# A change to a kernel

A Trainium2 kernel in raw Bass. Each change is traced through the code before it is run; then its result is given, and at the end why.

## The inputs

From the reference program:

~~~python
D_MODEL = 1024
BATCH = 1
SEQ = 512
DEPTH = 1
D_MIX = D_MODEL
D_LRU = D_MIX // 2
D_CONV = D_MIX - D_LRU
LRU_HEADS = 8
LRU_HEAD_DIM = D_LRU // LRU_HEADS
LRU_CONV_WIDTH = 4
LRU_C = 8.0
LRU_A_MIN = 0.9
LRU_A_MAX = 0.999
CONV_GROUPS = 8
CONV_GROUP_DIM = D_CONV // CONV_GROUPS
CONF_KERNEL = 31
PEER_HEADS = 8
PEER_N_KEYS = 128
PEER_N_EXPERTS = PEER_N_KEYS ** 2
PEER_D_QUERY = 256
PEER_HALF = PEER_D_QUERY // 2
PEER_TOPK = 16
PEER_BLOCK = 128
EPS = 1e-6
DEPTH_2 = 2
N_A_LAYERS = DEPTH_2 // 2
N_B_LAYERS = DEPTH_2 - N_A_LAYERS
MEM_TOKENS = 256
D_FF = 2816
HEAD_DIM = 64
MEM_HEADS = 4
MEM_WIDTH = MEM_HEADS * HEAD_DIM
MLSTM_HEADS = 4
MLSTM_HEAD_DIM = 192
MLSTM_WIDTH = MLSTM_HEADS * MLSTM_HEAD_DIM
MLSTM_CHUNK = 128
CONV_WIDTH = 4
DILATED_GROUPS = ((128, 1), (512, 4), (2048, 16))
HEADS_PER_GROUP = 4
N_DIL_HEADS = HEADS_PER_GROUP * len(DILATED_GROUPS)
DIL_WIDTH = N_DIL_HEADS * HEAD_DIM
A_IN_WIDTH = 4 * MLSTM_WIDTH + 2 * MLSTM_HEADS + MEM_WIDTH
def setup_inputs(seed=0):
    out = dict(first_inputs(seed))
    for name, value in second_inputs(seed + 1).items():
        if name != "x":
            out[name + "_2"] = value
    return out
def setup_inputs(seed=0):
    import zlib
    import numpy as np
    out = dict(_drawn_inputs(seed))
    spreads = {}
    factors = {'lru_b_rg': 6.167,
     'lru_b_ig': 5.49,
     'beta_lru': 3.066,
     'beta_conv': 2.846,
     'ffn1_norm_2': 4.884,
     'ffn2_norm_2': 5.554,
     'mix_norm_2': 4.38,
     'mem_norm_2': 8.0,
     'mem_q_norm_2': 8.0,
     'mem_k_norm_2': 8.0,
     'a_h_norm_2': 5.69,
     'b_q_norm_2': 8.0,
     'kv_norm_2': 8.0,
     'kv_k_norm_2': 8.0,
     'rel_bias_2': 3.005}
    for name, (base, spread) in spreads.items():
        noise = np.random.default_rng([zlib.crc32(name.encode()), seed]).standard_normal(out[name].shape)
        drawn = base * np.exp(spread * noise) if base else spread * noise
        out[name] = __import__('jax').numpy.asarray(drawn.astype(out[name].dtype))
    for name, factor in factors.items():
        out[name] = (out[name] * factor).astype(out[name].dtype)
    return out
~~~

## The kernel

This version passes the check below. Parts that the changes do not touch are left out, as marked.

~~~python
import itertools
from contextlib import ExitStack
import concourse.bass as bass
import numpy as np
from concourse import mybir
FP = mybir.dt.float32
FR = mybir.dt.float32r
HF = mybir.dt.float16
U32 = mybir.dt.uint32
ALU = mybir.AluOpType
ACT = mybir.ActivationFunctionType
AX = mybir.AxisListType.X
P = 128
T = 512
D = 1024
DC = D // P
TT = T // P
# ... lines 18 to 21 left out
CONF_TAPS, CONF_LEFT = 31, 15
HEADS, KEYS, TOPK = 8, 128, 16
# ... lines 24 to 28 left out
MEM_T, MEM_HEADS, HD = 256, 4, 64
LAYERS = 2
ATT_SCALE = HD ** -0.5
# ... lines 32 to 35 left out
DIL_HEADS, DIL_PER_GROUP = 12, 4
DIL_W = DIL_HEADS * HD
DILATIONS = ((128, 1), (512, 4), (2048, 16))
BUCKETS, MAX_DISTANCE = 32, 2048
# ... lines 40 to 46 left out
SLOTS = 4
PANEL = DC * P
# ... lines 49 to 54 left out
    at = 0
# ... lines 56 to 65 left out
IDENT, ONES, BLOCK, COUNT = 0, P, 2 * P, 3 * P
CONST_COLUMNS = 4 * P
TOEP = T + P
class Machine:
    def __init__(self, nc, ctx):
        self.nc, self.ctx = nc, ctx
        self.x = self.tensor("residual", DC, T)
        self.n_hi = self.tensor("normed_high", DC, T, dt=FR)
        self.n_lo = self.tensor("normed_low", DC, T, dt=FR)
# ... lines 75 to 77 left out
        self.sum = self.tensor("residual_squares", T)
        self.square = self.tensor("square", 2, T)
        self.const = self.tensor("constants", CONST_COLUMNS)
        self.vec = self.tensor("vectors", VEC_COLUMNS)
        self.banks = ctx.enter_context(nc.psum_tensor("banks", [P, 8, T], FP))
        self.bank = [self.banks[:, b, :] for b in range(8)]
# ... lines 84 to 88 left out
        self.used = self.sem("panels_used")
# ... lines 90 to 92 left out
        self.bank_free = [self.sem(f"bank_free{b}") for b in range(SLOTS)]
        self.panels = 0
        self.fills = 0
        self.spaces = 0
        self.eps = EPS
        self.hidden = self.sem("hidden_ready")
        self.vector_order = Order(self.sem("vector_order"))
# ... lines 100 to 102 left out
    def sem(self, name):
        if name not in self.sems:
            self.sems[name] = self.ctx.enter_context(self.nc.semaphore(name))
            self.reached[name] = 0
        return self.sems[name]
    def v(self, name, column=0):
        at = VEC[name] + column
        return self.vec[:, at:at + 1]
class Space:
    def __init__(self, m, ctx, name, floats):
        self.m, self.floats, self.at = m, floats, 0
        m.spaces += 1
        self.region = m.tensor(f"{name}_space{m.spaces}", floats, ctx=ctx)
    def cut(self, at, *dims):
        n = int(np.prod(dims))
        assert at + n <= self.floats, (at, dims)
        flat = self.region[:, at:at + n]
        if len(dims) == 1:
            return flat
        if len(dims) == 2:
            return flat.rearrange("p (a b) -> p a b", a=dims[0])
        return flat.rearrange("p (a b c) -> p a b c", a=dims[0], b=dims[1])
    def take(self, *dims):
        view = self.cut(self.at, *dims)
        self.at += int(np.prod(dims))
        return view
class Scratch:
    def __init__(self, space, at):
        self.space, self.at = space, at
    def cut(self, at, *dims):
        return self.space.cut(self.at + at, *dims)
class Count:
    def __init__(self, m, name, total):
        self.sem, self.base = m.sem(name), m.reached[name] if name in m.reached else 0
        m.reached[name] = self.base + total
class Order:
    def __init__(self, sem):
        self.sem, self.n = sem, 0
    def step(self, eng, ins):
        ins.then_inc(self.sem, 1)
        self.n += 1
        eng.wait_ge(self.sem, self.n)
def low_count(p):
    return p + 1 + SLOTS
# ... lines 147 to 152 left out
def load_panel(m, sp, p, s, source, width=PANEL):
# ... lines 154 to 167 left out
def split_low(m, pool, n, widths=(PANEL,)):
    first = m.panels
    body = len(widths) * SLOTS if len(widths) > 1 else SLOTS
    with pool.Fori(0, n // body) as i:
        for k in range(body):
            s, width = k % SLOTS, widths[k % len(widths)]
            split_low_panel(m, pool, i * body + (first + k), s, width)
def split_low_panel(m, pool, p, s, width=PANEL):
    for ready, done, at in ((m.half_high, m.half_low, slice(0, HALF)), (m.high, m.low, slice(HALF, width))):
# ... lines 177 to 179 left out
def part_products(m, pe, at, out, s, chunks, hi, lo, first, last, ready=None):
# ... lines 181 to 195 left out
        ins = m.nc.tensor.matmul(out, w_lo, hi(c), start=False, stop=(last and c == chunks - 1))
# ... lines 197 to 199 left out
def n_hi(m, tokens=slice(0, T)):
    return lambda c: m.n_hi[:, c, tokens]
def n_lo(m, tokens=slice(0, T)):
    return lambda c: m.n_lo[:, c, tokens]
# ... lines 204 to 210 left out
def panel_products(m, pe, n, tokens=slice(0, T), source=None):
    first, fill0 = m.panels, m.fills // SLOTS
    width = tokens.stop - tokens.start
    hi, lo = source or (n_hi(m, tokens), n_lo(m, tokens))
    with pe.Fori(0, n // SLOTS) as i:
        for s in range(SLOTS):
            pe.wait_ge(m.bank_free[s], i + (fill0 + 1))
            part_products(m, pe, i * SLOTS + low_count(first + s), m.bank[s][:, 0:width], s, DC, hi, lo, True, True)\
                .then_inc(m.used, 1)
def add_squares(m, dve, c):
    x = m.x[:, c, :]
    sq = m.sum if c == 0 else m.square[:, c % 2, :]
# ... lines 223 to 245 left out
        def _(pe):
            pe.sem_inc(m.used, PARTS)
            pe.sem_inc(m.half_used, PARTS)
            pe.sem_inc(m.hidden, 2)
            for b in range(SLOTS):
                pe.sem_inc(m.bank_free[b], 1)
def rms(m, src, dst, gain, chunks, width, scratch=None, residual=False):
    nc = m.nc
    sums = 1 if residual else chunks
    squared = Count(m, "norm_squared", 0 if residual else chunks)
    summed = Count(m, "norm_summed", sums)
    rooted = Count(m, "norm_rooted", 1)
# ... lines 258 to 261 left out
        space = scratch or Space(m, ctx, "norm", 10 * width)
        sq, out = space.cut(0, 4, width), space.cut(0, 8, width)
        root, inv = space.cut(8 * width, width), space.cut(9 * width, width)
# ... lines 265 to 281 left out
            def _(pe):
                if residual:
                    nc.tensor.matmul(total[:, 0:width], m.const[:, ONES:ONES + P], m.sum[:, :],
                                     start=True, stop=True).then_inc(summed.sem, 1)
                for c in range(0 if residual else chunks):
                    pe.wait_ge(squared.sem, squared.base + c + 1)
                    nc.tensor.matmul(total[:, 0:width], m.const[:, ONES:ONES + P], sq[:, c % 4, :],
                                     start=(c == 0), stop=(c == chunks - 1)).then_inc(summed.sem, 1)
            @block.gpsimd
            def _(pool):
                if not callable(dst):
                    input_low(m, pool, nc.gpsimd, range(0, chunks, 2), lambda c: out[:, c, :], dst, high)
# ... lines 294 to 322 left out
    def __init__(self, m):
        self.m = m
        self.summed = Count(m, "scale_summed", 1)
        self.rooted = Count(m, "scale_rooted", 1)
# ... lines 327 to 340 left out
    def __init__(self, m, gain, hi, lo):
        self.m, self.gain, self.hi, self.lo = m, gain, hi, lo
        self.fresh = Count(m, "residual_fresh", DC)
        self.high = Count(m, "next_high", DC)
# ... lines 345 to 350 left out
    def split_low(self, dve, c):
        dve.wait_ge(self.high.sem, self.high.base + c + 1)
        self.m.nc.vector.scalar_tensor_tensor(out=self.lo(c), in0=self.m.x[:, c, :], scalar=self.gain(c),
                                              in1=self.hi(c).bitcast(FP), op0=ALU.mult, op1=ALU.subtract)
# ... lines 355 to 362 left out
    first, turn0 = m.panels, m.panels // SLOTS
    with nc.Block() as block:
        @block.sync
        def _(sp):
            weight_panels(m, sp, dram, DC, ahead)
        @block.gpsimd
        def _(pool):
            split_low(m, pool, DC)
        @block.scalar
        def _(act):
            for c in range(DC):
                split_next(m, act, turn0 + c // SLOTS, c % SLOTS)
                if then and c:
                    then.split_high(act, c - 1)
            if then:
                then.split_high(act, DC - 1)
        @block.tensor
        def _(pe):
            panel_products(m, pe, DC)
# ... lines 382 to 399 left out
        space = Space(m, ctx, "hybrid", 29904)
# ... lines 401 to 417 left out
def hybrid_branches(m, io, space, ahead, then):
    nc = m.nc
    C4 = LRU_C4
    take = space.take
# ... lines 422 to 435 left out
    sq = take(C4, T)
# ... lines 437 to 439 left out
    inv = decay
    part = root[:, C4:C4 + 2, :]
    V = m.v
# ... lines 443 to 445 left out
    IN, OUT = 4 * C4, DC
    first, out_first = m.panels, m.panels + 4 * C4
    fill0 = m.fills // SLOTS
# ... lines 449 to 452 left out
    side = m.sem("mix_side_loaded")
# ... lines 454 to 456 left out
    scale = RowScale(m)
# ... lines 458 to 469 left out
    squared = m.sem("gln_squared")
    summed = m.sem("gln_summed")
    rooted = m.sem("gln_rooted")
# ... lines 473 to 483 left out
        def _(sp):
            sp.dma_start(gate_w, io["lru_gates"]).then_inc(side, 16)
            weight_panels(m, sp, io["w_in"], IN, panels_ahead(io["w_out"]))
            m.panels += IN
            weight_panels(m, sp, io["w_out"], OUT, ahead)
            m.panels -= IN
            sp.wait_ge(side, 16)
        @block.gpsimd
        def _(pool):
            split_low(m, pool, IN)
            pool.wait_ge(loaded, 32)
            for k in range(PE_TAPS):
                if k >= DIAGS:
                    pool.wait_ge(diag_used, k - DIAGS + 1)
                nc.gpsimd.tensor_scalar(diag[:, k % DIAGS, :], m.const[:, IDENT:IDENT + P],
                                        V("conf_w", k), None, ALU.mult).then_inc(diag_ready, 1)
            m.panels += IN
            split_low(m, pool, OUT)
            m.panels -= IN
# ... lines 503 to 859 left out
GATHERED = 128
DENSE = T - GATHERED
COPIES = P // GATHERED
# ... lines 863 to 868 left out
ROWS = 4
# ... lines 870 to 872 left out
def panels_ahead(dram, at=0, widths=(PANEL,) * SLOTS):
# ... lines 874 to 881 left out
def route(m, io, found):
    nc = m.nc
    first = m.panels
    u_first = first + HP
    U = ROUTE_PANELS
    side = m.sem("route_keys_loaded")
    q_ready = m.sem("route_q_ready")
    s_done = m.sem("route_scores_done")
    scale = RowScale(m)
# ... lines 891 to 895 left out
    stored = [m.sem(f"parked_stored{s}") for s in range(SLOTS)]
    NEVER = -3.0e38
    with ExitStack() as ctx:
        space = Space(m, ctx, "route", 26112 - SLOTS * GATHERED)
        take = space.take
# ... lines 901 to 906 left out
        hot = s2.rearrange("p (h a) (b k) -> p (h a b) k", a=1, k=TOPK)
# ... lines 908 to 919 left out
            def _(sp):
                sp.dma_start(keys, io["keys"]).then_inc(side, 16)
                weight_panels(m, sp, io["w_q"], HP, panels_ahead(io["experts"]))
                with sp.Fori(0, U // SLOTS) as i:
                    for k in range(SLOTS):
                        load_panel(m, sp, i * SLOTS + (u_first + SLOTS + k), k, panel(io["experts"], i * SLOTS + SLOTS + k))
                        sp.wait_ge(activated, i * SLOTS + k + 1)
                        sp.dma_start(panel(io["parked"], i * SLOTS + k, DENSE), buffers[:, k, :]).then_inc(stored[k], 16)
                sp.wait_ge(side, 16)
            @block.gpsimd
            def _(pool):
                for k in range(SLOTS):
                    pool.sem_inc(stored[k], 16)
                split_low(m, pool, HP + U)
# ... lines 934 to 1037 left out
def spread_gates(m, io, found, picked):
    nc = m.nc
    first, turn0, fill0 = m.panels, m.panels // SLOTS, m.fills // SLOTS
    U0 = ROUTE_PANELS
    U = SPREAD_PANELS
# ... lines 1043 to 1048 left out
    stored = [m.sem(f"parked_stored{s}") for s in range(SLOTS)]
    rows_ready = m.sem("spread_rows_ready")
    done = m.sem("spread_products")
    evac = m.sem("spread_evacuated")
# ... lines 1053 to 1060 left out
    with ExitStack() as ctx:
        space = Space(m, ctx, "spread", 2 * KEYS * SPREAD_T + SLOTS * DENSE + TT * HEADS + KEYS)
# ... lines 1063 to 1079 left out
        with nc.Block() as block:
            @block.vector
            def _(dve):
# ... lines 1083 to 1090 left out
                own = found[0:GATHERED, 0, :]
# ... lines 1092 to 1102 left out
                value = m.bank[6][:, GATHERED:T]
# ... lines 1104 to 1124 left out
            def _(pool):
                for h in range(2):
                    pool.sem_inc(gate_stored[h], 16)
                split_low(m, pool, U)
# ... lines 1129 to 1223 left out
class Picked:
    def __init__(self, m, ctx):
        self.expert = m.tensor("picked_experts", PICKS, dt=U32, ctx=ctx)
        self.gate = m.tensor("picked_gates", PICKS, ctx=ctx)
# ... lines 1228 to 1240 left out
        self.copied = m.sem("picked_copied")
# ... lines 1242 to 1252 left out
def use_rows(m, dve, picked, step):
    for k in range(PICKS):
        halves = picked.rows[:, k % ROWS, :].rearrange("p (w a n) -> p w a n", w=2, a=2)
# ... lines 1256 to 1274 left out
def parked_experts(m, io, picked):
    nc = m.nc
    E = EXPERT_GROUP
    U = LATE_PANELS
    U0 = ROUTE_PANELS + SPREAD_PANELS
    u_first, u_turn = m.panels, (m.panels - U0) // SLOTS
    first, turn0, fill0 = m.panels + U, (m.panels + U) // SLOTS, (m.fills + U) // SLOTS
    N = PARKED * E
    activated = m.sem("parked_activated")
    stored = [m.sem(f"parked_stored{s}") for s in range(SLOTS)]
# ... lines 1285 to 1289 left out
    with ExitStack() as ctx:
        space = Space(m, ctx, "parked", 2 * E * DENSE + (2 + SLOTS) * DENSE)
        gates = space.take(DENSE // SPREAD_T, E * SPREAD_T)
        value = space.take(E, DENSE)
# ... lines 1294 to 1308 left out
        with nc.Block() as block:
            @block.sync
            def _(sp):
# ... lines 1312 to 1319 left out
                def load(g, c):
                    load_panel(m, sp, g * E + (first + SLOTS + c), c % SLOTS, panel(io["experts"], g * E + (N + SLOTS + c)))
                def group(g, ahead):
# ... lines 1323 to 1342 left out
            def _(pool):
                pool.wait_ge(picked.turned, 1)
                for k in range(U + N):
                    split_low_panel(m, pool, u_first + k, k % SLOTS)
                    fetch_rows(m, pool, io, picked, k)
            @block.scalar
            def _(act):
                for k in range(U):
                    activate(m, act, buffers, (u_first + k) // SLOTS, k % SLOTS, u_turn, activated, stored)
                    weigh_rows(m, act, picked, k)
                for k in range(N):
                    split_next(m, act, turn0 + k // SLOTS, k % SLOTS)
                    weigh_rows(m, act, picked, U + k)
            @block.tensor
            def _(pe):
# ... lines 1358 to 1363 left out
                def group(g, h):
# ... lines 1365 to 1374 left out
            def _(dve):
# ... lines 1376 to 1380 left out
                own = lambda part: part[:, :, 0:GATHERED].bitcast(FP).unsqueeze(2).to_broadcast([P, DC, COPIES, GATHERED])
# ... lines 1382 to 1406 left out
def experts(m, io, picked, ahead):
# ... lines 1408 to 1410 left out
    first, turn0, fill0 = m.panels, m.panels // SLOTS, m.fills // SLOTS
# ... lines 1412 to 1418 left out
    with ExitStack() as ctx:
        space = Space(m, ctx, "experts", E * DENSE + (SLOTS + 2) * DENSE)
# ... lines 1421 to 1429 left out
        squared = m.sem("expert_squared")
# ... lines 1431 to 1435 left out
        with nc.Block() as block:
# ... lines 1437 to 1457 left out
            def _(pool):
                for k in range(GROUPS * 2 * E):
                    split_low_panel(m, pool, first + k, k % SLOTS)
                    fetch_rows(m, pool, io, picked, step0 + k)
            @block.tensor
            def _(pe):
                def group(g, last):
# ... lines 1465 to 1574 left out
class NormedScale:
    def __init__(self, m):
        self.m = m
        self.summed = Count(m, "normed_summed", 2)
        self.outer = Count(m, "normed_outer", 1)
        self.rooted = Count(m, "normed_rooted", 2)
    def sums(self, pe):
        m = self.m
        for bank, total in ((m.bank[6], m.sum[:, :]), (m.bank[7], m.square[:, 0, :])):
# ... lines 1584 to 1593 left out
        m, vec, order = self.m, self.m.nc.vector, self.m.vector_order
# ... lines 1595 to 1597 left out
        vec.scalar_tensor_tensor(out=total, in0=m.bank[7][:, :], scalar=1.0 / D, in1=total, op0=ALU.mult, op1=ALU.add)\
# ... lines 1599 to 1606 left out
def swiglu(m, gate_w, up_w, down_w, ahead, source, scale=RowScale, then=None, in_place=False):
    nc = m.nc
    run = m.panels
    first, turn0, fill0 = m.panels, m.panels // SLOTS, m.fills // SLOTS
# ... lines 1611 to 1617 left out
    scale = scale and scale(m)
    stored = m.sem("result_stored")
    result = Count(m, "result_ready", 0 if then else DC)
    INSIDE = DC if in_place else 0
    with ExitStack() as ctx:
# ... lines 1623 to 1625 left out
        at = lambda t, f: t[:, bass.ds(f, 1), :].rearrange("p o t -> p (o t)")
        def place(f):
            return (m.n_hi[:, f, :], m.n_lo[:, f, :]) if f < INSIDE else (hi[:, f - INSIDE, :], lo[:, f - INSIDE, :])
        with nc.Block() as block:
# ... lines 1630 to 1646 left out
            def _(pool):
                split_low(m, pool, 2 * FC)
                m.panels += 2 * FC
                split_low(m, pool, DOWN, DOWN_WIDTHS)
                m.panels -= 2 * FC
# ... lines 1652 to 1685 left out
            def _(dve):
# ... lines 1687 to 1714 left out
                for c in range(DC):
                    dve.wait_ge(m.used, used_count(down + 3 * c + 2))
# ... lines 1717 to 1724 left out
                    dve.sem_inc(m.bank_free[c % 4], 1)
                    if then:
                        then.finish(dve, c)
    m.panels = down + DOWN
    m.fills += 2 * FC + DC
def head_rms(m, src, dst, gain, chunks, width, scratch):
    nc = m.nc
    sq = scratch.cut(0, 4, width)
    root = scratch.cut(4 * width, 4, width)
    squared = Count(m, "head_squared", chunks)
    summed = Count(m, "head_summed", chunks)
    rooted = Count(m, "head_rooted", chunks)
    scaled = Count(m, "head_scaled", chunks)
    with nc.Block() as block:
        @block.scalar
        def _(act):
            def roots(c):
                act.wait_ge(summed.sem, summed.base + c + 1)
                nc.scalar.activation(root[:, c % 4, :], m.bank[4 + c % 4][:, 0:width], ACT.Sqrt, bias=m.eps,
                                     scale=1.0 / HD).then_inc(rooted.sem, 1)
            for c in range(chunks):
                if c >= 4:
                    act.wait_ge(scaled.sem, scaled.base + c - 3)
                nc.scalar.activation(sq[:, c % 4, :], src(c), ACT.Square).then_inc(squared.sem, 1)
# ... lines 1749 to 1752 left out
        def _(pe):
            for c in range(chunks):
                pe.wait_ge(squared.sem, squared.base + c + 1)
                if c >= 4:
                    pe.wait_ge(rooted.sem, rooted.base + c - 3)
                nc.tensor.matmul(m.bank[4 + c % 4][:, 0:width], m.const[:, BLOCK:BLOCK + P], sq[:, c % 4, :],
                                 start=True, stop=True).then_inc(summed.sem, 1)
        @block.vector
        def _(dve):
            for c in range(chunks):
                dve.wait_ge(rooted.sem, rooted.base + c + 1)
                m.vector_order.step(dve, nc.vector.reciprocal(root[:, c % 4, :], root[:, c % 4, :]))
                nc.vector.scalar_tensor_tensor(out=dst(c), in0=src(c), scalar=gain(c), in1=root[:, c % 4, :],
                                               op0=ALU.mult, op1=ALU.mult).then_inc(scaled.sem, 1)
def memory_keys_values(m, io, contexts):
# ... lines 1768 to 1774 left out
    done = m.sem("memory_products")
    read = m.sem("memory_read")
    with ExitStack() as own:
        scratch = Space(m, own, "memory_norm", 10 * MEM_T)
        space = Space(m, own, "memory_inputs", (1 + LAYERS) * DC * MEM_T + LAYERS * DC * 2 * MEM_HEADS * HD)
        mem = space.take(DC, MEM_T)
        normed = [space.take(DC, MEM_T) for _ in range(LAYERS)]
        w = [space.take(DC, 2 * MEM_HEADS * HD) for _ in range(LAYERS)]
        with nc.Block() as block:
            @block.sync
            def _(sp):
                sp.dma_start(mem, io["mem"]).then_inc(mem_loaded, 16)
                for i in range(LAYERS):
                    sp.dma_start(w[i], io["w_mem_kv"][i]).then_inc(w_loaded[i], 16)
                sp.wait_ge(mem_loaded, 16)
        rms(m, lambda c: mem[:, c, :], lambda c: normed[0][:, c, :], lambda c: m.v("mem_g", c), DC, MEM_T, scratch)
        inv = scratch.cut(9 * MEM_T, MEM_T)
# ... lines 1792 to 1797 stand in the diff
            @block.tensor
            def _(pe):
                for i in range(LAYERS):
                    pe.wait_ge(w_loaded[i], 16)
                    if i:
                        pe.wait_ge(again, DC)
                    for j in range(4):
                        if i:
                            pe.wait_ge(read, j + 1)
# ... lines 1807 to 1812 left out
                        ins.then_inc(done, 1)
            @block.scalar
            def _(act):
                for k in range(4 * LAYERS):
                    i, j = divmod(k, 4)
                    act.wait_ge(done, k + 1)
                    dst = keys[i][:, j, :] if j < 2 else values[i][:, j - 2, :]
                    nc.scalar.activation(dst, m.bank[4 + j][:, 0:MEM_T], ACT.Copy).then_inc(read, 1)
        head_rms(m, lambda c: keys[c // 2][:, c % 2, :], lambda c: keys[c // 2][:, c % 2, :],
# ... lines 1822 to 1831 stand in the diff
        c, off = h // 2, HD * (h % 2)
        heads.append(Head(q=lambda t, c=c, off=off: q[off:off + HD, c, t * P:(t + 1) * P],
# ... lines 1834 to 1840 stand in the diff
    H = len(heads)
    units = [(t, bunch) for t in range(TT) for bunch in bunches]
    U = len(units)
    at = [0] + list(itertools.accumulate(len(bunch) for _, bunch in units))
    N = at[U]
    wide = lambda t, h: (heads[h].span(t)[1] - heads[h].span(t)[0]) * P
    sequence = [(t, h) for t, bunch in units for h in bunch]
    kept = []
    for w in range(2):
        place = {}
        for h in range(H):
            place[h] = space.take(max(wide(t, h) for t in range(w, TT, 2)))
        kept.append(place)
    pt = space.take(4, T)
    W = max(len(bunch) for bunch in bunches)
    top, negtop = space.take(4, W), space.take(4, W)
    den, inv = space.take(4, W), space.take(4, W)
# ... lines 1858 to 1867 left out
    def own(bunch):
# ... lines 1869 to 1873 left out
    def scores(g):
        t, h = sequence[g]
        return kept[t % 2][h][:, 0:wide(t, h)]
# ... lines 1877 to 1882 left out
    with nc.Block() as block:
        @block.tensor
        def _(pe):
# ... lines 1886 to 1904 left out
            def turn(g):
# ... lines 1906 to 1909 left out
                for j in range(wide(*sequence[g]) // P):
                    ins = nc.tensor.transpose(m.bank[4 + g % 2][:, j * P:(j + 1) * P], row[:, j * P:(j + 1) * P],
                                              m.const[:, IDENT:IDENT + P])
# ... lines 1913 to 1922 left out
        def _(dve):
            order = m.vector_order
            def read(g):
                t, h = sequence[g]
                src = m.bank[g % 4][:, 0:wide(t, h)]
                dve.wait_ge(s_done.sem, s_done.base + g + 1)
# ... lines 1929 to 1937 stand in the diff
                tp, ng = top[:, i % 4, :], negtop[:, i % 4, :]
                bunch = units[i][1]
                n, G = len(bunch), own(bunch)
                dve.wait_ge(s_read.sem, s_read.base + at[i + 1])
                for k in range(n):
                    ins = nc.vector.reduce_max(tp[:, k:k + 1], scores(at[i] + k), AX)
# ... lines 1944 to 1947 left out
            def weigh(i):
                dn, iv = den[:, i % 4, :], inv[:, i % 4, :]
                bunch = units[i][1]
                n, G = len(bunch), own(bunch)
# ... lines 1952 to 1977 left out
        def _(act):
# ... lines 1979 to 1987 left out
            def copy(g):
                n = wide(*sequence[g])
                act.wait_ge(turned.sem, turned.base + g + 1)
                nc.scalar.activation(pt[:, g % 4, 0:n], m.bank[4 + g % 2][:, 0:n], ACT.Copy).then_inc(pt_ready.sem, 1)
            def values(pair):
                t, h = sequence[2 * pair]
                act.wait_ge(v_done.sem, v_done.base + pair + 1)
                nc.scalar.activation(m.n_hi[:, heads[h].chunk, t * P:(t + 1) * P], m.bank[6 + pair % 2][:, 0:P],
                                     ACT.Copy).then_inc(v_high.sem, 1)
# ... lines 1997 to 2005 left out
SECOND_SEL, SECOND_MASK = 0, ML_HEADS * P
SECOND_HOT = SECOND_MASK + P
SECOND_COLUMNS = SECOND_HOT + TOEP
def turn_values(m, pe, act, values_t, values, chunks, turned, read):
    for j in range(chunks):
        bank = m.bank[4 + j % 4]
        if pe:
            if j >= 4:
                pe.wait_ge(read.sem, read.base + j - 3)
# ... lines 2015 to 2024 left out
    at = {0: 0, 1: P, 2: 5 * HD, 3: 7 * HD, 4: 9 * HD, 5: 12 * HD}
    return at[full], at[c] + p0
def turn_value(m, pe, act, values_t, values, c, turned, read):
    bank = m.bank[4 + c % 4]
# ... lines 2029 to 2035 left out
    src = bank[:, :].rearrange("p (t a) -> p t a", t=TT)
    if c in (1, 4):
        at = value_columns(0 if c == 1 else 2)[1]
        m.nc.scalar.activation(values[:, :, at:at + HD], src[:, :, 0:HD], ACT.Copy)
        ins = m.nc.scalar.activation(values[:, :, at + P:at + P + HD], src[:, :, HD:P], ACT.Copy)
    else:
        at = value_columns(ML_FULL.index(c))[0]
        ins = m.nc.scalar.activation(values[:, :, at:at + P], src, ACT.Copy)
    ins.then_inc(read.sem, 1)
def mlstm_cell(m, io, memory, space, ahead):
    nc = m.nc
    take = space.take
    PAD = T + 4
    QK = 2 * ML_CHUNKS
    C = ML_CHUNKS
    IN = len(CELL_ORDER)
# ... lines 2052 to 2061 left out
    second = take(SECOND_HOT)
# ... lines 2063 to 2068 left out
    sq = m.square
    neg_m = [rows[:, h, :] for h in range(ML_HEADS)]
    guard = [rows[:, ML_HEADS + h, :] for h in range(ML_HEADS)]
    first, fill0 = m.panels, m.fills // SLOTS
    side = m.sem("ml_side_loaded")
    evac = Count(m, "projection_evacuated", IN)
# ... lines 2075 to 2079 left out
    spread = m.sem("ml_rows_spread")
# ... lines 2081 to 2090 left out
    scale = RowScale(m)
    M_AT, G_AT, TURN_AT = 10, 15, (18, 19, 20, 21, 23, 25)
    with nc.Block() as block:
        @block.sync
        def _(sp):
            sp.dma_start(second, io["second"][:, 0:SECOND_HOT]).then_inc(side, 16)
            weight_panels(m, sp, io["a_w_in"], IN, ahead)
            sp.wait_ge(side, 16)
        @block.gpsimd
        def _(pool):
            split_low(m, pool, IN)
# ... lines 2102 to 2202 left out
        def _(dve):
# ... lines 2204 to 2207 left out
            for j, (kind, c) in enumerate(CELL_ORDER):
# ... lines 2209 to 2215 left out
                if kind == "qk":
                    for tap in range(ML_TAPS):
                        src, tapw = pq[:, c, tap:tap + T], m.v("a_conv", tap * QK + c)
# ... lines 2219 to 2242 left out
                    ins = vec.scalar_tensor_tensor(out=qm[:, k, :], in0=qm[:, k, :], scalar=m.v("mem_q", 0),
                                                   in1=qm_root[:, k, :], op0=ALU.mult, op1=ALU.mult)
# ... lines 2245 to 2252 left out
    scores = m.sem("ml_scores_done")
    exps = m.sem("ml_exp_done")
    weights = m.sem("ml_weights_ready")
    summed = m.sem("ml_cell_sums")
    squared = m.sem("ml_squared")
# ... lines 2258 to 2260 left out
    rooted = m.sem("ml_norm_rooted")
# ... lines 2262 to 2267 left out
    with nc.Block() as block:
# ... lines 2269 to 2307 left out
        def _(pool):
            def low(c):
                pool.wait_ge(high, c + 1)
                nc.gpsimd.tensor_tensor(m.n_lo[:, c, :], cell[:, c, :], m.n_hi[:, c, :].bitcast(FP), ALU.subtract)
            for h in range(H):
                if h >= 2:
                    pool.wait_ge(exps, (h - 1) * TT)
                nc.gpsimd.tensor_tensor(sets[h % 2][1], neg_m[h].rearrange("p (s t) -> p s t", s=TT),
                                        mask.unsqueeze(1).to_broadcast([P, TT, P]), ALU.add).then_inc(negated, 1)
            for c in range(4):
                low(c)
        @block.scalar
        def _(act):
            def exponents(h):
                w, diag = sets[h % 2]
                act.wait_ge(negated, h + 1)
                for sb in range(TT):
                    bias = ccol[:, sb, h:h + 1]
# ... lines 2326 to 2329 left out
            def squares(h):
                act.wait_ge(summed, h + 1)
                if h:
                    act.wait_ge(total, h)
                for i in range(2):
                    nc.scalar.activation(sq[:, i, :], num(h)[i][:, :], ACT.Square).then_inc(squared, 1)
            def norm_root(h):
# ... lines 2337 to 2339 left out
                nc.scalar.activation(root[h % 2], m.bank[3][:, :], ACT.Sqrt, scale=1.0 / ML_HD).then_inc(rooted, 1)
            def highs(h):
                act.wait_ge(scaled, h + 1)
                for c in closes[h]:
                    nc.scalar.activation(m.n_hi[:, c, :], cell[:, c, :], ACT.Copy).then_inc(high, 1)
# ... lines 2345 to 2359 left out
        def _(dve):
            order, vec = m.vector_order, nc.vector
            def weigh(h):
                w = sets[h % 2][0]
                for sb in range(TT):
                    n = T - sb * P
                    dve.wait_ge(exps, h * TT + sb + 1)
                    dve.wait_ge(scores, h * TT + (sb + 1 if sb < 2 else TT))
# ... lines 2368 to 2372 left out
            def close(h):
                p1 = HD - ML_HALF[h][1]
                rest = slice(p1, p1 + HD)
                dve.wait_ge(squared, 2 * h + 2)
# ... lines 2377 to 2383 left out
            def finish(h):
                dve.wait_ge(rooted, h + 1)
                order.step(dve, vec.reciprocal(root[h % 2], root[h % 2]))
# ... lines 2387 to 2397 left out
                    finish(h - 1)
            close(H - 1)
            finish(H - 1)
            for c in (4, 5):
                dve.wait_ge(high, c + 1)
# ... lines 2403 to 2408 stand in the diff
    N = 2 * K6
    first = m.panels
    keys, values = kept.take(K6, T), kept.take(TT, DIL_W)
    scale = RowScale(m)
    evac = Count(m, "projection_evacuated", N)
# ... lines 2414 to 2437 stand in the diff
                        then.split_high(act, j)
                turn_values(m, None, act, values_t, values, K6, v_turned, v_read)
            @block.vector
            def _(dve):
                dve.sem_inc(then.fresh.sem, DC)
                scale.inverse(dve)
                for j in range(N):
                    out = keys[:, j, :] if j < K6 else values_t[:, j - K6, :]
                    dve.wait_ge(m.used, used_count(first + j))
                    m.vector_order.step(dve, nc.vector.tensor_tensor(out, m.bank[j % 4][:, :], m.sum[:, :], ALU.mult))
                    dve.sem_inc(m.bank_free[j % 4], 1)
                    dve.sem_inc(evac.sem, 1)
                    if j < DC:
                        then.split_low(dve, j)
        m.panels += N
        m.fills += N
        head_rms(m, lambda c: keys[:, c, :], lambda c: keys[:, c, :], lambda c: m.v("kv_k"), K6, T, space)
# ... lines 2455 to 2461 stand in the diff
    K6 = DIL_W // P
# ... lines 2463 to 2527 stand in the diff
        span = (lambda t: (max(t - 1, 0), t + 1)) if g == 0 else (lambda t: (0, t + 1))
        heads.append(Head(
            q=lambda t, c=c, off=off: q[off:off + HD, c, t * P:(t + 1) * P],
# ... lines 2531 to 2538 stand in the diff
    attention(m, heads, space, bunches)
def swiglu_ahead(io, which, layer):
    return [(panel(io[f"ffn{which}_{('gate', 'up')[s % 2]}"], layer * FC + s // 2), PANEL) for s in range(SLOTS)]
def first_block(m, io, ahead):
    hybrid_mixer(m, io, panels_ahead(io["w_q"]), NextInput(m, next_gain(m, "ffn_g"), *own_input(m)))
    product_key_experts(m, io, ahead)
def product_key_experts(m, io, ahead):
    with ExitStack() as kept:
        picked = Picked(m, kept)
        with ExitStack() as ctx:
            found = m.tensor("found_experts", TT, 3 * HEADS * TOPK, ctx=ctx)
# ... lines 2550 to 2565 left out
def second_block(m, io):
    feed_forward(m, io, 1, 0, panels_ahead(io["a_w_in"]), source=own_input(m), scale=NormedScale,
                 then=NextInput(m, next_gain(m, "mix2_g"), *own_input(m)))
    with ExitStack() as both:
        with ExitStack() as first:
            memory = memory_keys_values(m, io, (first, both))
# ... lines 2572 to 2577 left out
        feed_forward(m, io, 2, 1, (), source=source, in_place=True)
# ... lines 2579 to 2594 left out
        m.io = io
# ... lines 2596 to 2635 left out
    io = {"constants": constants(), "second": second_constants()}
    vec = np.zeros((P, VEC_COLUMNS), np.float32)
    def put(name, cols):
        vec[:cols.shape[0], VEC[name]:VEC[name] + cols.shape[1]] = cols
    for name, key in (("mix_g", "mix_norm_g"), ("ffn_g", "ffn_norm_g"), ("final_g", "final_norm_g"),
                      ("ffn1_g", "ffn1_norm_2"), ("ffn2_g", "ffn2_norm_2"), ("mix2_g", "mix_norm_2"),
                      ("mem_g", "mem_norm_2"), ("kv_g", "kv_norm_2"), ("lru_w", "lru_conv_w"),
                      ("lru_b", "lru_conv_b"), ("b_rg", "lru_b_rg"), ("b_ig", "lru_b_ig"),
                      ("lam", "lru_lambda"), ("conf_b", "conf_conv_b"), ("conf_g", "conf_norm_g"),
                      ("conf_nb", "conf_norm_b"), ("beta_lru", "beta_lru"), ("beta_conv", "beta_conv"),
# ... lines 2646 to 2700 left out
def build(nc, shapes):
# ... lines 2702 to 2707 left out
    io["bias_lines"] = nc.dram_tensor("dilated_bias_lines", (DIL_HEADS, P, TOEP), FP).ap()
# ... lines 2709 to 2718 left out
~~~

## The check

Each version is built for the chip and then run in the instruction-level simulator with its race detector on. The run must end, and the outputs must be finite and agree with the reference within bounds. A version can fail by a data race, a semaphore race, a deadlock, NaN or inf, wrong values, a read of memory that it has not written, or a refusal by the build. The simulator fills memory that was never written with NaN and refuses most reads of bytes that still belong to an earlier tile.

## Change 1, to the kernel above

~~~diff
--- before.py
+++ after.py
@@ -1792,6 +1792,8 @@
         with nc.Block() as block:
             @block.vector
             def _(dve):
+                for key, query in ((m.v("kv_k"), m.v("b_q")), (m.v("mem_k", 1), m.v("mem_q", 1))):
+                    nc.vector.tensor_tensor(key, key, query, ALU.mult)
                 for c in range(DC):
                     nc.vector.scalar_tensor_tensor(out=normed[1][:, c, :], in0=mem[:, c, :], scalar=m.v("mem_g", DC + c),
                                                    in1=inv, op0=ALU.mult, op1=ALU.mult).then_inc(again, 1)
@@ -1822,10 +1824,11 @@
                  lambda c: m.v("mem_k", c // 2), 2 * LAYERS, MEM_T, scratch)
     return list(zip(keys, values))
 class Head:
-    def __init__(self, q, k, value, span, bias, group, chunk, off):
+    def __init__(self, q, k, value, span, bias, group, chunk, off, scale=None):
+        self.scale = scale or (lambda t: ATT_SCALE)
         self.q, self.k, self.value, self.span = q, k, value, span
         self.bias, self.group, self.chunk, self.off = bias, group, chunk, off
-def memory_heads(q, memory, first_group, first_chunk):
+def memory_heads(q, memory, first_group, first_chunk, scale=None):
     keys, values = memory
     heads = []
     for h in range(MEM_HEADS):
@@ -1834,7 +1837,7 @@
                           k=lambda a, b, c=c, off=off: keys[off:off + HD, c, a * P:b * P],
                           value=lambda s, h=h: values[:, s, h * HD:(h + 1) * HD],
                           span=lambda t: (0, MEM_T // P), bias=None, group=first_group + h,
-                          chunk=first_chunk + c, off=off))
+                          chunk=first_chunk + c, off=off, scale=scale and scale(h)))
     return heads
 def attention(m, heads, space, bunches):
     nc = m.nc
@@ -1929,9 +1932,9 @@
                 if t >= 2:
                     dve.wait_ge(turned.sem, turned.base + g - 2 * H + 1)
                 if heads[h].bias is None:
-                    ins = nc.vector.tensor_scalar(scores(g), src, ATT_SCALE, None, ALU.mult)
+                    ins = nc.vector.tensor_scalar(scores(g), src, heads[h].scale(t), None, ALU.mult)
                 else:
-                    ins = nc.vector.scalar_tensor_tensor(out=scores(g), in0=src, scalar=ATT_SCALE, in1=heads[h].bias(t),
+                    ins = nc.vector.scalar_tensor_tensor(out=scores(g), in0=src, scalar=heads[h].scale(t), in1=heads[h].bias(t),
                                                          op0=ALU.mult, op1=ALU.add)
                 ins.then_inc(s_read.sem, 1)
             def tops(i):
@@ -2403,6 +2406,35 @@
                 vec.tensor_tensor(m.n_lo[:, c, :], cell[:, c, :], m.n_hi[:, c, :].bitcast(FP), ALU.subtract)
     space.at = values_at
     attention(m, memory_heads(qm, memory, 0, C), space, [[0, 1], [2, 3]])
+class BiasLines:
+    def __init__(self, m, io, space):
+        self.m, self.io, self.K = m, io, BUCKETS + len(DILATIONS)
+        self.hot, self.table = space.cut(6 * T, TOEP), space.cut(6 * T + TOEP, DIL_HEADS)
+        self.line = space.cut(8 * T, TOEP)
+        self.side = m.sem("dil_side_loaded")
+        self.done = m.sem("dil_line_products")
+        self.copied = m.sem("dil_line_read")
+        self.stored = m.sem("dil_line_stored")
+    def load(self, sp):
+        sp.dma_start(self.hot[0:self.K, :], self.io["second"][0:self.K, SECOND_HOT:SECOND_COLUMNS]).then_inc(self.side, 16)
+        sp.dma_start(self.table[0:self.K, :], self.io["rel_bias"]).then_inc(self.side, 16)
+    def products(self, pe):
+        pe.wait_ge(self.side, 32)
+        for j in range(2):
+            self.m.nc.tensor.matmul(self.m.bank[4 + j][0:DIL_HEADS, 0:TOEP // 2], self.table[0:self.K, :],
+                                    self.hot[0:self.K, j * TOEP // 2:(j + 1) * TOEP // 2], start=True, stop=True)\
+                .then_inc(self.done, 1)
+    def read(self, act):
+        for j in range(2):
+            act.wait_ge(self.done, j + 1)
+            self.m.nc.scalar.activation(self.line[0:DIL_HEADS, j * TOEP // 2:(j + 1) * TOEP // 2],
+                                        self.m.bank[4 + j][0:DIL_HEADS, 0:TOEP // 2], ACT.Copy).then_inc(self.copied, 1)
+    def store(self, sp):
+        sp.wait_ge(self.copied, 2)
+        sp.dma_start(self.io["bias_lines"], self.line[0:DIL_HEADS, :].unsqueeze(1).to_broadcast([DIL_HEADS, P, TOEP]))\
+            .then_inc(self.stored, 16)
+    def landed(self, sp):
+        sp.wait_ge(self.stored, 16)
 def shared_keys_values(m, io, ahead, kept, source, then):
     nc = m.nc
     K6 = DIL_W // P
@@ -2414,24 +2446,30 @@
     v_turned = Count(m, "values_turned", K6)
     v_read = Count(m, "values_turned_read", K6)
     with ExitStack() as own:
-        space = Space(m, own, "kv", 8 * T)
+        space = Space(m, own, "kv", 10 * T)
+        lines = BiasLines(m, io, space)
         values_t = space.cut(0, K6, T)
         with nc.Block() as block:
             @block.sync
             def _(sp):
+                lines.load(sp)
+                lines.store(sp)
                 weight_panels(m, sp, io["w_kv"], N, ahead)
+                lines.landed(sp)
             @block.gpsimd
             def _(pool):
                 split_low(m, pool, N)
             @block.tensor
             def _(pe):
                 scale.sums(pe)
+                lines.products(pe)
                 panel_products(m, pe, N, source=source)
                 pe.wait_ge(evac.sem, evac.base + N)
                 turn_values(m, pe, None, values_t, values, K6, v_turned, v_read)
             @block.scalar
             def _(act):
                 scale.root(act)
+                lines.read(act)
                 for j in range(N):
                     split_next(m, act, first // SLOTS + j // SLOTS, j % SLOTS)
                     if j < DC:
@@ -2455,7 +2493,7 @@
     return keys, values
 def dilated_layer(m, io, shared, memory):
     with ExitStack() as ctx:
-        space = Space(m, ctx, "dilated", 22624)
+        space = Space(m, ctx, "dilated", 22688)
         dilated_attention(m, io, shared, memory, space, panels_ahead(io["b_w_out"]))
 def dilated_attention(m, io, shared, memory, space, ahead):
     nc = m.nc
@@ -2463,65 +2501,76 @@
     keys, values = shared
     q = space.take(DC, T)
     bias = [space.take(2 * P if h < DIL_PER_GROUP else T) for h in range(DIL_HEADS)]
-    hot = space.cut(space.at, TOEP)
-    line = space.cut(space.at + TOEP, TOEP)
-    table = space.cut(space.at + 2 * TOEP, DIL_HEADS)
-    K = BUCKETS + len(DILATIONS)
-    first = m.panels
-    side = m.sem("dil_side_loaded")
-    line_done = m.sem("dil_line_products")
-    line_read = m.sem("dil_line_read")
-    line_stored = m.sem("dil_line_stored")
+    inv = space.take(TT, 2 * DC)
+    sq = space.cut(space.at, DC, T)
+    first, fill0 = m.panels, m.fills // SLOTS
     spread = m.sem("dil_bias_spread")
+    evac = Count(m, "head_scaled", DC)
+    squared, summed = Count(m, "head_squared", DC), Count(m, "head_summed", DC)
+    rooted = Count(m, "head_rooted", 1)
+    halves = m.const[:, BLOCK:BLOCK + P].rearrange("p (b a) -> p b a", b=2)[:, :, 0]
     scratch = io["bias_lines"]
     scale = RowScale(m)
     with nc.Block() as block:
         @block.sync
         def _(sp):
-            sp.dma_start(hot[0:K, :], io["second"][0:K, SECOND_HOT:SECOND_COLUMNS]).then_inc(side, 16)
-            sp.dma_start(table[0:K, :], io["rel_bias"]).then_inc(side, 16)
+            for h in range(DIL_HEADS):
+                n = 2 * P if h < DIL_PER_GROUP else T
+                sp.dma_start(bias[h], bass.AP(scratch.tensor, h * P * TOEP + P - 1 + T - n, [[TOEP - 1, P], [1, n]]))\
+                    .then_inc(spread, 16)
             weight_panels(m, sp, io["b_w_q"], DC, ahead)
+            sp.wait_ge(spread, 16 * DIL_HEADS)
+        @block.gpsimd
+        def _(pool):
+            split_low(m, pool, DC)
         @block.tensor
         def _(pe):
-            pe.wait_ge(side, 32)
-            for j in range(2):
-                nc.tensor.matmul(m.bank[4 + j][0:DIL_HEADS, 0:TOEP // 2], table[0:K, :],
-                                 hot[0:K, j * TOEP // 2:(j + 1) * TOEP // 2], start=True, stop=True)\
-                  .then_inc(line_done, 1)
+            def head_sums(c):
+                pe.wait_ge(squared.sem, squared.base + c + 1)
+                for t in range(TT):
+                    ins = nc.tensor.matmul(m.bank[6][:, 2 * (t * DC + c):2 * (t * DC + c) + 2], sq[:, c, t * P:(t + 1) * P],
+                                           halves, start=True, stop=True)
+                ins.then_inc(summed.sem, 1)
             scale.sums(pe)
-            panel_products(m, pe, DC)
+            for j in range(DC):
+                s = j % SLOTS
+                pe.wait_ge(m.bank_free[s], j // SLOTS + fill0 + 1)
+                part_products(m, pe, low_count(first + j), m.bank[s], s, DC, n_hi(m), n_lo(m), True, True)\
+                    .then_inc(m.used, 1)
+                if j >= 2:
+                    head_sums(j - 2)
+            head_sums(DC - 2)
+            head_sums(DC - 1)
         @block.scalar
         def _(act):
-            for j in range(2):
-                act.wait_ge(line_done, j + 1)
-                nc.scalar.activation(line[0:DIL_HEADS, j * TOEP // 2:(j + 1) * TOEP // 2],
-                                     m.bank[4 + j][0:DIL_HEADS, 0:TOEP // 2], ACT.Copy).then_inc(line_read, 1)
+            def square(c):
+                act.wait_ge(evac.sem, evac.base + c + 1)
+                nc.scalar.activation(sq[:, c, :], q[:, c, :], ACT.Square).then_inc(squared.sem, 1)
             scale.root(act)
             for j in range(DC):
                 split_next(m, act, first // SLOTS + j // SLOTS, j % SLOTS)
+                if j:
+                    square(j - 1)
+            square(DC - 1)
+            act.wait_ge(summed.sem, summed.base + DC)
+            nc.scalar.activation(inv.rearrange("p t h -> p (t h)"), m.bank[6][:, 0:TT * 2 * DC], ACT.Sqrt,
+                                 bias=m.eps, scale=1.0 / HD).then_inc(rooted.sem, 1)
         @block.vector
         def _(dve):
+            order, vec = m.vector_order, nc.vector
             scale.inverse(dve)
             for j in range(DC):
                 dve.wait_ge(m.used, used_count(first + j))
-                nc.vector.tensor_tensor(q[:, j, :], m.bank[j % 4][:, :], m.sum[:, :], ALU.mult)\
-                  .then_inc(m.bank_free[j % 4], 1)
-        @block.gpsimd
-        def _(pool):
-            pool.wait_ge(line_read, 2)
-            pool.dma_start(scratch, line[0:DIL_HEADS, :].unsqueeze(1).to_broadcast([DIL_HEADS, P, TOEP]))\
-                .then_inc(line_stored, 16)
-            split_low(m, pool, DC)
-            pool.wait_ge(line_stored, 16)
-            for h in range(DIL_HEADS):
-                n = 2 * P if h < DIL_PER_GROUP else T
-                pool.dma_start(bias[h], bass.AP(scratch.tensor, h * P * TOEP + P - 1 + T - n, [[TOEP - 1, P], [1, n]]))\
-                    .then_inc(spread, 16)
-            pool.wait_ge(spread, 16 * DIL_HEADS)
+                order.step(dve, vec.tensor_tensor(q[:, j, :], m.bank[j % 4][:, :], m.sum[:, :], ALU.mult))
+                dve.sem_inc(m.bank_free[j % 4], 1)
+                dve.sem_inc(evac.sem, 1)
+            flat = inv.rearrange("p t h -> p (t h)")
+            dve.wait_ge(rooted.sem, rooted.base + 1)
+            order.step(dve, vec.reciprocal(flat, flat))
+            order.step(dve, vec.tensor_scalar(flat, flat, ATT_SCALE, None, ALU.mult))
     m.panels += DC
     m.fills += DC
-    gain = lambda c: m.v("b_q") if c < K6 else m.v("mem_q", 1)
-    head_rms(m, lambda c: q[:, c, :], lambda c: q[:, c, :], gain, DC, T, Scratch(space, space.at))
+    of_token = lambda h: lambda t: inv[:, t, h:h + 1]
     heads = []
     for h in range(DIL_HEADS):
         c, off, g = h // 2, HD * (h % 2), h // DIL_PER_GROUP
@@ -2531,8 +2580,8 @@
             k=lambda a, b, c=c, off=off: keys[off:off + HD, c, a * P:b * P],
             value=lambda s, h=h: values[:, s, h * HD:(h + 1) * HD], span=span,
             bias=lambda t, h=h, span=span: bias[h][:, (span(t)[0] - t - 1) * P:],
-            group=h % DIL_PER_GROUP, chunk=c, off=off))
-    heads += memory_heads(q[:, K6:DC, :], memory, DIL_PER_GROUP, K6)
+            group=h % DIL_PER_GROUP, chunk=c, off=off, scale=of_token(h)))
+    heads += memory_heads(q[:, K6:DC, :], memory, DIL_PER_GROUP, K6, lambda h: of_token(DIL_HEADS + h))
     half = DIL_PER_GROUP // 2
     bunches = [[g * DIL_PER_GROUP + part * half + k for g in range(DIL_HEADS // DIL_PER_GROUP) for k in range(half)]
                for part in range(2)] + [list(range(DIL_HEADS, DIL_HEADS + MEM_HEADS))]
~~~

### Trace

**Step 1, hunks in order.**
- `memory_keys_values`: two in-place DVE products on `m.vec`, `kv_k *= b_q` and `mem_k[1] *= mem_q[1]`.
- `Head` and `memory_heads`: a `scale` callable, defaulting to `ATT_SCALE`.
- `attention.read`: the scalar operand becomes `heads[h].scale(t)`.
- `BiasLines`: new class over the kv space, banks 4 and 5, four semaphores and DRAM `bias_lines`.
- `shared_keys_values`: space 8T to 10T, with line work on SP, PE and ACT.
- `dilated_layer`: space 22624 to 22688 floats.
- `dilated_attention`: line work and `head_rms` removed; `inv`, `sq`, bank 6 and `head_*` counts used; bias loads moved from Pool to SP.
- Heads: `of_token` scales passed.

**Step 2, gain folding.** Is the algebra right, and are the columns ready? The old score is sum(q·iq·gq·k·ik·gk)·ATT. `iq` depends only on token and head, so it leaves the sum; gq·gk can sit in the key gain. Memory `head_rms` uses `m.v("mem_k", c // 2)` over four chunks, so column 1 serves only layer 1, whose query gain was `m.v("mem_q", 1)`. Layer 0 still applies `m.v("mem_q", 0)` in the mLSTM cell. `kv_k` is read in `shared_keys_values`, called after `memory_keys_values` because that call stands first in `second_block`.

The two DVE instructions have no semaphore. Their neighbours read `mem_g` columns, which are other bytes. The Trainium skill warns that adjacent DVE instructions do not make read-after-write safe, but the modified columns are first read in `head_rms`, in a later Block, after waits on ACT's `rooted`. All operands are fp32 `[P,1]` at partition 0, so no quadrant differs. No second multiplication occurs, since the loop runs once.

**Step 3, BiasLines addresses.** T=512, TOEP=640, K=35. `hot` is 3072..3712, `table` 3712..3724, `line` 4096..4736, under 5120. `values_t` is 0..3072. These are disjoint inside the Block. The later `head_rms` scratch is 0..4096 and starts after `lines.landed(sp)`.

Two loads share `side`; PE waits 32, the full sum, so partial increments cannot satisfy it. PE writes `[12,320]` into banks 4 and 5, ACT copies halves 0..320 and 320..640, `copied` reaches 2, then SP stores. The store repeats its source along a step-0 dimension, while each destination element is named once; no cast or accumulate is asked for, so SP may issue it.

**Step 4, can the kv Block hang?** SP blocks on `copied` 2 before any weight load. ACT runs `scale.root`, then `lines.read`; PE runs `scale.sums`, then `lines.products`. The products need only `side`, issued first by SP. `RowScale` bodies are left out, but it stands ahead of the panels in the passing code also and its printed counts (`scale_summed`, `scale_rooted`) involve PE, ACT and DVE. No printed edge leads from these to this Block's weight loads, so no cycle appears.

**Step 5, banks 4 and 5 in kv.** Could `turn_values` overwrite bank 4 while ACT still copies the line? For j=0 it has no read wait of its own. PE first waits `evac.base + N`, N=12. Finishing twelve panels with four slots requires splits made by ACT in this Block, and those come after `lines.read` in ACT's queue, which the skill calls strict FIFO.

Could `RowScale` use bank 4 or 5, making the new products overwrite a total not yet read? Its bank is left out. The removed order put products into 4 and 5 and then `scale.sums(pe)` with no visible wait for ACT's line read; a shared bank would have collided there. That is inference rather than a printed line, and it remains a small risk.

**Step 6, DRAM hand-over.** Does a bias load see the lines? `lines.landed` holds SP until `stored` is 16 in kv. Dilated SP issues its twelve reads in a later Block on the same engine, after that wait. Offset and steps are unchanged. `sp.wait_ge(spread, 16 * DIL_HEADS)` demands all 192, so every bias is present before `attention`.

**Step 7, dilated space.** `q` 4096, biases 4·256 + 8·512 = 5120, `inv` 64: `at` is 9280. `sq` is 9280..13376, inside 22688, and dead before `attention` takes those floats. Attention's start moves by 64 and the space grows by 64. In SBUF: 22688 + 6144 for shared keys and values + 1024 for layer-1 memory = 29856 floats, against the passing hybrid space of 29904. That leaves 192 bytes by the printed takes; the exact size of `kept` is left out.

**Step 8, PE, ACT and DVE loop.** Trip 0: PE waits `bank_free[0] >= fill0+1`, then `low_count(first)`, matching `panel_products` at i=0. DVE writes q[0], `order.step` waits for completion, then `bank_free` and `evac` rise. ACT trip 1 splits, then squares chunk 0 at `evac` base+1. PE trip 2 finishes panel 2, then `head_sums(0)` waits `squared` base+1.

Trip 5: `head_sums(3)` needs square(3), in ACT trip 4, after `split_next` for 4. If that split needs the slot of panel first+4 freed, PE has already finished panel 4; if it prepares panel first+4, PE has needed it already. Either reading leaves no cycle. The end: `head_sums(7)` needs square(7), which needs only evac 8. ACT then waits `summed` base+8 and DVE waits `rooted` base+1. Totals are 8, 8, 8 and 1, equal to the Counts.

**Step 9, bank 6.** `halves` picks BLOCK columns 0 and 64, one per 64-partition head. The stationary operand is `sq[:, c, t*P:(t+1)*P]`, moving `[128,2]`, output `[128,2]` at column 16t+2c. Tokens therefore land on partitions. c=0,t=0 writes 0..1; c=3,t=2 writes 38..39; c=7,t=3 writes 62..63. ACT reads 0..64, all written.

Does repeated `start=True` erase earlier columns? The skill states that `first_mm` clears bits, not data, across the bank, and nothing here accumulates, so the values stay. If `RowScale` used bank 6, its reads precede evac 1 through `scale.root` and `scale.inverse`, and PE's first sum follows that through `squared`. ACT reads only after the last sums; PE matmuls complete in order, so one increment per four is sound.

**Step 10, scale values.** `inv` flat index is 16t+h with h=2c+half, matching bank 6. It becomes sqrt(sum/64+eps), reciprocal, times `ATT_SCALE`, each DVE step waited. Head 12+h maps to chunk 6+h//2, agreeing with `q[:, K6:DC, :]`. Scores have queries on partitions, so `inv[:, t, h:h+1]` is the right `[P,1]` scalar. With PSUM `src` there is one tensor input from PSUM, and `in1` is in SBUF, all from partition 0. Bias is still added unscaled.

**Step 11, weighing.** No fault is established. The riskiest new access is the bank-6 read of sums from separate matmuls; `act.wait_ge(summed.sem, summed.base + DC)` closes it. Remaining doubt lies in the unseen `RowScale` bank and the narrow space margin. The forecast is a pass.

Verdict before the run: it passes the check (chance of passing: 86 in 100).

### Result

The version passed the check.

## Why change 1 passed

A near version failed with a data race:

~~~text
RaceCondition: Single-core race (core 0)
READ(dilated_space13) without proper synchronization with prior op WRITE(dilated_space13) which is DVE instruction #2554, but this READ is only synchronized with DVE instructions through #2553.
Prior Instruction I-18645 : DVE TensorTensor wait:S[panels_used]>=551 out=[dt.float32@dilated_space13_set:[[22688, 128], [1, 512]]] in=[dt.float32@banks_set:[[4096, 128], [1, 512]], dt.float32@residual_squares_set:[[512, 128], [1, 512]]] op=AluOpType.mult  update:S[bank_free0]++1
[cut]
~~~

From that version to this one:

~~~diff
--- before.py
+++ after.py
@@ -2562,5 +2562,6 @@
             for j in range(DC):
                 dve.wait_ge(m.used, used_count(first + j))
-                vec.tensor_tensor(q[:, j, :], m.bank[j % 4][:, :], m.sum[:, :], ALU.mult).then_inc(m.bank_free[j % 4], 1)
+                order.step(dve, vec.tensor_tensor(q[:, j, :], m.bank[j % 4][:, :], m.sum[:, :], ALU.mult))
+                dve.sem_inc(m.bank_free[j % 4], 1)
                 dve.sem_inc(evac.sem, 1)
             flat = inv.rearrange("p t h -> p (t h)")
~~~

The easiest place to break is the new hand-over of `q` from DVE to ACT. `square(c)` waits `evac.sem` and reads `q[:, c, :]`. The signal it waits for, `dve.sem_inc(evac.sem, 1)`, is a separate instruction rather than an update on the product.

The rule comes from a skill page: an increment on a sequencer instruction such as a `nop`, with no wait or explicit drain ahead of it that covers the work, shows only that earlier work was dispatched, not completed. `order.step` closes it. It attaches `vector_order` to the `tensor_tensor` and makes DVE wait for that value before either `sem_inc` is reached, so `evac` rises only after the write to `q` has completed.

The near version attached only `.then_inc(m.bank_free[j % 4], 1)` to the product and then issued the `evac` increment with no wait. Its message shows this: I-18645, a DVE TensorTensor writing `dilated_space13` with `update:S[bank_free0]++1`, is instruction #2554, while the read is synchronized only through #2553. The message is cut before the reader; likely it is ACT's `ACT.Square`, the only ACT work released by `evac`. The differing lines are exactly the product and its `bank_free` increment.

The trace in hindsight. Step 8 decided it: "order.step waits for completion, then bank_free and evac rise". It states the protection but raises no suspicion there, and step 11 ranks bank 6 as the riskiest access instead.

Step 2 is false where it says "that call stands first in `second_block`": `feed_forward(m, io, 1, 0, ...)` stands first, and the `shared_keys_values` call is in left-out lines.

The other numbers recount: 9280, 13376, 29856 floats against 29904, columns 38..39.

Steps 4, 5 and 9 rest on the unseen `RowScale`, step 8 on the unseen `split_next`, and step 7 on the unseen size of `kept`. The pass settles the space and `RowScale` bank doubts for the checker; no chip run is shown.

To carry over. When a change adds a reader on another engine that waits for a standalone `sem_inc`, check that the producing instruction's own completion is waited for before that `sem_inc` is issued.
